# A change to a kernel

A Trainium2 kernel in Tile. Each change is traced through the code before it is run; then its result is given, and at the end why.

## The inputs

From the reference program:

~~~python
D_MODEL = 1024
BATCH = 1
SEQ = 1024
DEPTH = 1
PLE_DIM = 256
N_HEADS = 8
N_KV = 2
HPG = N_HEADS // N_KV
HEAD_DIM = 64
ROT_DIM = HEAD_DIM // 4
ROPE_THETA = 500000.0
CMP_BLOCK = 32
CMP_STRIDE = 16
CMP_HIDDEN = 128
SEL_BLOCK = 64
SEL_TOPK = 16
WINDOW = 512
Q_BLOCK = 128
CONV_CH = 512
CONV_WIDTH = 31
FFN_DIM = 2816
FFN_CONV_WIDTH = 3
EPS = 1e-6
NEG = -1e30
FORCED_SCORE = 1e6
ATT_W = N_HEADS * HEAD_DIM
KV_W = N_KV * HEAD_DIM
IN_COLS = ATT_W + 6 * KV_W + 3 * N_HEADS + 2 * CONV_CH + 2 * D_MODEL
kernel_name = "hybrid_nsa_conformer_convffn_block"
_first_inputs = setup_inputs
_narrow_inputs = setup_inputs
~~~

The reference program's inputs, by name, type and shape:

~~~text
x: float32 [1, 1024, 1024]
p: float32 [1, 1, 1024, 256]
positions: int32 [1, 1024]
norm_mix_g: float32 [1, 1024]
w_in: float32 [1, 1024, 4376]
pe_k: float32 [1, 32, 64]
pe_v: float32 [1, 32, 64]
cmp_k_w1: float32 [1, 2048, 128]
cmp_k_w2: float32 [1, 128, 64]
cmp_v_w1: float32 [1, 2048, 128]
cmp_v_w2: float32 [1, 128, 64]
conv_dw_w: float32 [1, 31, 1, 512]
conv_dw_b: float32 [1, 512]
conv_ln_g: float32 [1, 512]
conv_ln_b: float32 [1, 512]
w_a: float32 [1, 512, 1024]
w_b: float32 [1, 512, 1024]
w_o: float32 [1, 1024, 1024]
norm_ffn_g: float32 [1, 1024]
w_up: float32 [1, 1024, 5632]
ffn_dw_w: float32 [1, 3, 1, 5632]
ffn_dw_b: float32 [1, 5632]
w_down: float32 [1, 2816, 1024]
norm_ple_g: float32 [1, 1024]
w_ple_gate: float32 [1, 1024, 1024]
w_ple_proj: float32 [1, 256, 1024]
norm_final_g: float32 [1024]
~~~

## The kernel

This version passes the check below.

~~~python
from contextlib import ExitStack
import numpy as np
import concourse.bass as bass
import concourse.tile as tile
from concourse import mybir
from concourse._compat import with_exitstack
F32 = mybir.dt.float32
F32R = mybir.dt.float32r
BF16 = mybir.dt.bfloat16
I32 = mybir.dt.int32
AF = mybir.ActivationFunctionType
OP = mybir.AluOpType
AX = mybir.AxisListType
P = 128
T = 1024
D = 1024
KD = D // P
NCH = T // P
FFN = 2816
NF = FFN // P
CONV_CH = 512
CONV_W = 31
NEG = -1e30
EPS = 1e-6
N_CMP = 63
FG = 2
NGA = 4
C_Q, C_KC, C_VC, C_SEL, C_WIN, C_GLU, C_GA, C_GB = 0, 512, 640, 768, 1024, 1304, 2328, 3352
O_GMIX, O_GFFN, O_GPLE, O_GFIN = 0, 8, 16, 24
O_CW = 32
O_CB = O_CW + 4 * CONV_W
O_LG = O_CB + 4
O_LB = O_LG + 4
O_FW = O_LB + 4
O_FB = O_FW + 44 * 3
O_PEK = O_FB + 44
O_PEV = O_PEK + 16
N_PAR = O_PEV + 16
INV_FREQ = [500000.0 ** (-i / 16.0) for i in range(0, 16, 2)]
INV_FREQ = [float(np.float32(500000.0) ** (-np.float32(i) / np.float32(16))) for i in range(0, 16, 2)]
MAGIC = 12582912.0
TWO_PI = 2.0 * float(np.pi)
PI_1 = 6.28125
PI_2 = 2029.0 / 2.0 ** 20
PI_3 = TWO_PI - PI_1 - PI_2
@with_exitstack
def block_kernel(ctx, tc, xT, pT, pos, par_d, w_in, ck1, ck2, cv1, cv2, w_a, w_b, w_o, w_up, w_down,
                 w_pg, w_pp, outT):
    nc = tc.nc
    sb = ctx.enter_context(tc.tile_pool(name="sb", bufs=1))
    dr = ctx.enter_context(tc.tile_pool(name="dr", bufs=1, space=bass.MemoryType.DRAM))
    BUFS = {"sums": 3, "nm": 4, "rr": 3, "U": 16, "K": 4, "V": 4, "PS": 4, "PW": 4, "Q": 2, "PT": 2, "H": 4, "M": 4, "raw": 2, "wh": 2, "wl": 2}
    count = [0]
    def t(tag, shape, dt=F32):
        count[0] += 1
        return sb.tile(shape, dt, name=f"{tag}_{count[0]}", tag=tag, bufs=BUFS.get(tag, 1))
    PB = {}
    psum = [None, None]
    def psum_banks(**banks):
        if psum[0] is not None:
            psum[0].__exit__(None, None, None)
        psum[0] = tc.tile_pool(name="ps", bufs=1, space=bass.MemoryType.PSUM, reuse_waits="tile")
        psum[1] = psum[0].__enter__()
        PB.clear()
        PB.update(banks)
    def ps(tag, shape):
        count[0] += 1
        return psum[1].tile(shape, F32, name=f"ps{tag}_{count[0]}", tag="ps" + tag, bufs=PB[tag])
    psum_banks(A=2, PT=2, O=1, F=1)
    def f(ap):
        return ap.bitcast(F32)
    def split_w(raw, shape, hi_tag="wh", lo_tag="wl"):
        hi = t(hi_tag, shape, F32R)
        lo = t(lo_tag, shape, F32R)
        nc.scalar.activation(hi, raw, AF.Copy)
        nc.gpsimd.tensor_tensor(lo, raw, f(hi), op=OP.subtract)
        return hi, lo
    def load_w(src, shape, hi_tag="wh", lo_tag="wl", raw_tag="raw"):
        raw = t(raw_tag, shape)
        nc.sync.dma_start(raw, src)
        return split_w(raw, shape, hi_tag, lo_tag)
    def mm3(out, lh, ll, rh, rl, start, stop):
        nc.tensor.matmul(out, lh, rh, start=start, stop=False)
        nc.tensor.matmul(out, lh, rl, start=False, stop=False)
        nc.tensor.matmul(out, ll, rh, start=False, stop=stop)
    def wcols(w, c0, n, k0=0, k1=KD):
        return w[k0 * P:k1 * P, c0:c0 + n].rearrange("(k p) c -> p k c", p=P)
    par = sb.tile([P, N_PAR], F32, name="par")
    nc.sync.dma_start(par, par_d)
    ident = sb.tile([P, P], F32, name="ident")
    nc.gpsimd.memset(ident, 0.0)
    nc.gpsimd.affine_select(out=ident, in_=ident, pattern=[[-1, P]], compare_op=OP.not_equal, fill=1.0,
                            base=0, channel_multiplier=1)
    ones = sb.tile([P, 1], F32, name="ones")
    nc.vector.memset(ones, 1.0)
    Rs = sb.tile([P, T], F32, name="Rs")
    rT = sb.tile([P, NCH], F32, name="rT")
    rTs = sb.tile([P, NCH], F32, name="rTs")
    mhalf = sb.tile([P, NCH], F32, name="mhalf")
    nc.vector.memset(mhalf, -0.5)
    HALF = [slice(0, 512), slice(512, 1024)]
    def rstd(sq):
        pt = ps("F", [P, NCH])
        for c in range(NCH):
            nc.tensor.matmul(pt[:, c:c + 1], sq[c // 4][:, (c % 4) * P:(c % 4 + 1) * P], ones, start=True, stop=True)
        nc.vector.tensor_scalar(rT, pt, 1.0 / D, EPS, op0=OP.mult, op1=OP.add)
        nc.gpsimd.tensor_tensor(rT, rT, mhalf, op=OP.pow)
        for hf in range(2):
            pr = ps("PT", [P, 512])
            for c in range(4):
                cc = hf * 4 + c
                nc.tensor.matmul(pr[:, c * P:(c + 1) * P], rT[:, cc:cc + 1].to_broadcast([P, P]), ident,
                                 start=True, stop=True)
            nc.scalar.activation(Rs[:, HALF[hf]], pr, AF.Copy)
    def split_gain(j, src, goff, uh, ul):
        g = par[:, goff + j:goff + j + 1]
        nc.scalar.activation(uh, src, AF.Copy, scale=g)
        nc.vector.scalar_tensor_tensor(ul, src, g, f(uh), op0=OP.mult, op1=OP.subtract)
    def new_sq():
        return [t("PW", [P, 512]) for _ in range(2)]
    def add_sq(j, src, sq, eng):
        for hf in range(2):
            if j == 0:
                nc.scalar.activation(sq[hf], src[:, HALF[hf]], AF.Square)
            else:
                s = t("PW", [P, 512])
                nc.scalar.activation(s, src[:, HALF[hf]], AF.Square)
                eng.tensor_tensor(sq[hf], sq[hf], s, op=OP.add)
    uh = [t("U", [P, T], F32R) for _ in range(KD)]
    ul = [t("U", [P, T], F32R) for _ in range(KD)]
    sq = new_sq()
    xts = []
    w_first = load_w(wcols(w_in, C_GLU, P), [P, KD, P])
    for k in range(KD):
        xt = t("H" if k < 4 else "M", [P, T])
        nc.sync.dma_start(xt, xT[k * P:(k + 1) * P, :])
        split_gain(k, xt, O_GMIX, uh[k], ul[k])
        xts.append(xt)
    for k in range(KD):
        add_sq(k, xts[k], sq, nc.vector)
    rstd(sq)
    nc.vector.tensor_scalar(rTs, rT, 0.125, None, op0=OP.mult)
    rTh = sb.tile([P, NCH], F32, name="rTh")
    nc.vector.tensor_scalar(rTh, rT, 0.5, None, op0=OP.mult)
    scr = t("Q", [P, T])
    msk = sb.tile([P, 6, P], BF16, name="msk")
    nc.gpsimd.memset(scr, 0.0)
    nc.gpsimd.affine_select(out=scr[:, 0:P], in_=scr[:, 0:P], pattern=[[-1, P]], compare_op=OP.is_ge,
                            fill=NEG, base=0, channel_multiplier=1)
    nc.gpsimd.affine_select(out=scr[:, P:2 * P], in_=scr[:, P:2 * P], pattern=[[1, P]],
                            compare_op=OP.is_gt, fill=NEG, base=0, channel_multiplier=-1)
    cms = scr[:, 512:632]
    nc.gpsimd.affine_select(out=cms, in_=cms, pattern=[[-16, 120]], compare_op=OP.is_ge, fill=NEG,
                            base=16 * 56 - 31, channel_multiplier=1)
    nc.vector.memset(msk, 0.0)
    nc.vector.tensor_copy(msk[:, 5, :], scr[:, 0:P])
    nc.vector.tensor_copy(msk[:, 0, :], scr[:, P:2 * P])
    cmask = sb.tile([P, 120], BF16, name="cmask")
    nc.vector.tensor_copy(cmask, cms)
    valid = sb.tile([P, 1], F32, name="valid")
    nc.gpsimd.memset(valid, 1.0)
    nc.gpsimd.affine_select(out=valid, in_=valid, pattern=[[0, 1]], compare_op=OP.is_ge, fill=0.0,
                            base=-31, channel_multiplier=1)
    NP = NCH + 1
    posi = sb.tile([P, NP], I32, name="posi")
    nc.vector.memset(posi, 0)
    nc.sync.dma_start(posi[:, 0:NCH], bass.AP(tensor=pos.tensor, offset=pos.offset, ap=[[1, P], [P, NCH]]))
    nc.sync.dma_start(posi[0:N_CMP, NCH:NP],
                      bass.AP(tensor=pos.tensor, offset=pos.offset + 31, ap=[[16, N_CMP], [1, 1]]))
    posf = sb.tile([P, NP], F32, name="posf")
    nc.vector.tensor_copy(posf, posi)
    tg = t("PW", [P, 256])
    inv = tg[:, 0:8]
    for i in range(8):
        nc.vector.memset(inv[:, i:i + 1], INV_FREQ[i])
    cosT = sb.tile([P, NP, 8], F32, name="cosT")
    sinT = sb.tile([P, NP, 8], F32, name="sinT")
    ang = tg[:, 16:16 + NP * 8].rearrange("p (c i) -> p c i", i=8)
    kk = tg[:, 128:128 + NP * 8].rearrange("p (c i) -> p c i", i=8)
    nc.vector.tensor_tensor(ang, posf[:, :, None].to_broadcast([P, NP, 8]),
                            inv[:, None, :].to_broadcast([P, NP, 8]), op=OP.mult)
    nc.vector.tensor_scalar(kk, ang, 1.0 / TWO_PI, MAGIC, op0=OP.mult, op1=OP.add)
    nc.vector.tensor_scalar(kk, kk, -MAGIC, None, op0=OP.add)
    for cst in (PI_1, PI_2, PI_3):
        nc.vector.scalar_tensor_tensor(ang, kk, -cst, ang, op0=OP.mult, op1=OP.add)
    PIF = 3.1415925
    nc.vector.tensor_scalar(ang, ang, PIF, -PIF, op0=OP.min, op1=OP.max)
    nc.scalar.activation(sinT, ang, AF.Sin)
    nc.vector.tensor_scalar(ang, ang, TWO_PI / 4, None, op0=OP.add)
    nc.vector.tensor_scalar(kk, ang, PIF, -TWO_PI, op0=OP.is_gt, op1=OP.mult)
    nc.vector.tensor_tensor(ang, ang, kk, op=OP.add)
    nc.vector.tensor_scalar(ang, ang, PIF, -PIF, op0=OP.min, op1=OP.max)
    nc.scalar.activation(cosT, ang, AF.Sin)
    def rope(v, cos, sin, shape):
        n = int(np.prod(shape[1:]))
        tm = t("PW", [P, 4, 64])
        tm = [tm[:, i, :] for i in range(4)]
        def vw(a):
            a = a[:shape[0], :n]
            if len(shape) == 4:
                return a.rearrange("p (a b c) -> p a b c", b=shape[2], c=shape[3])
            if len(shape) == 3:
                return a.rearrange("p (a b) -> p a b", b=shape[2])
            return a
        tm = [vw(a) for a in tm]
        lo = (slice(None),) * (len(shape) - 1) + (slice(0, 8),)
        hi = (slice(None),) * (len(shape) - 1) + (slice(8, 16),)
        x1, x2 = v[lo], v[hi]
        e = nc.vector
        e.tensor_tensor(tm[0], x1, cos, op=OP.mult)
        e.tensor_tensor(tm[1], x2, sin, op=OP.mult)
        e.tensor_tensor(tm[2], x2, cos, op=OP.mult)
        e.tensor_tensor(tm[3], x1, sin, op=OP.mult)
        e.tensor_tensor(x1, tm[0], tm[1], op=OP.subtract)
        e.tensor_tensor(x2, tm[2], tm[3], op=OP.add)
    def z_tile(wh, wl, o=0):
        pz = ps("A", [P, T])
        for k in range(KD):
            for hf in range(2):
                s = slice(hf * 512, (hf + 1) * 512)
                mm3(pz[:, s], wh[:, k, o:o + P], wl[:, k, o:o + P], uh[k][:, s], ul[k][:, s],
                    k == 0, k == KD - 1)
        return pz
    pending = []
    def bg(n):
        for _ in range(min(n, len(pending))):
            pending.pop(0)()
    nc.vector.tensor_scalar(par[:, O_CW:O_CB], par[:, O_CW:O_CB], 0.5, None, op0=OP.mult)
    cw = par[:, O_CW:O_CB].rearrange("p (j k) -> p j k", k=CONV_W)
    acc = [None] * 4
    def conv_tap(j, y, tap):
        s = CONV_W - 1 - tap
        a = acc[j]
        w = cw[:, j, tap:tap + 1]
        if s == 0:
            nc.vector.tensor_scalar(a, y, w, par[:, O_CB + j:O_CB + j + 1], op0=OP.mult, op1=OP.add)
        else:
            nc.vector.scalar_tensor_tensor(a[:, s:], y[:, :T - s], w, a[:, s:], op0=OP.mult, op1=OP.add)
    def start_conv(j, y):
        acc[j] = t("H", [P, T])
        conv_tap(j, y, CONV_W - 1)
    for j in range(4):
        wa = w_first if j == 0 else load_w(wcols(w_in, C_GLU + j * P, P), [P, KD, P])
        pa = z_tile(*wa)
        ya = t("Q", [P, T])
        nc.vector.tensor_tensor(ya, pa, Rs, op=OP.mult)
        wb = load_w(wcols(w_in, C_GLU + 512 + j * P, P), [P, KD, P])
        pb = z_tile(*wb)
        yb = t("Q", [P, T])
        nc.vector.tensor_tensor(yb, pb, Rs, op=OP.mult)
        nc.scalar.activation(yb, yb, AF.Tanh, scale=0.5)
        y = t("PS", [P, T])
        nc.vector.scalar_tensor_tensor(y, yb, 1.0, ya, op0=OP.add, op1=OP.mult)
        pending.append(lambda j=j, y=y: start_conv(j, y))
        for tap in range(CONV_W - 2, -1, -1):
            pending.append(lambda j=j, y=y, tap=tap: conv_tap(j, y, tap))
    c_d = dr.tile([CONV_CH, T], F32, name="c_d")
    def ln_half(hf):
        nt = [t("PS", [P, 2, CONV_CH]) for _ in range(2)]
        st = []
        def one(c):
            n = nt[c // 2][:, c % 2, :]
            pt = ps("PT", [P, CONV_CH])
            for j in range(4):
                cc = hf * 4 + c
                nc.tensor.transpose(pt[:, j * P:(j + 1) * P], acc[j][:, cc * P:(cc + 1) * P], ident)
            nc.scalar.activation(n, pt, AF.Copy)
            s6 = t("s6", [P, 6])
            nc.vector.bn_stats(s6, n)
            mv = t("mv", [P, 2])
            nc.vector.bn_aggr(mv, s6)
            rs = t("lrs", [P, 1])
            nc.vector.tensor_scalar(rs, mv[:, 1:2], EPS, None, op0=OP.add)
            nc.gpsimd.tensor_tensor(rs, rs, mhalf[:, 0:1], op=OP.pow)
            nc.vector.tensor_scalar(n, n, mv[:, 0:1], rs, op0=OP.subtract, op1=OP.mult)
        def back(j):
            pt = ps("PT", [P, 512])
            for c in range(4):
                nc.tensor.transpose(pt[:, c * P:(c + 1) * P], nt[c // 2][:, c % 2, j * P:(j + 1) * P], ident)
            v = t("PW", [P, 512])
            nc.scalar.activation(v, pt, AF.Identity, scale=par[:, O_LG + j:O_LG + j + 1],
                                 bias=par[:, O_LB + j:O_LB + j + 1])
            th = t("PW", [P, 512])
            nc.scalar.activation(th, v, AF.Tanh, scale=0.5)
            nc.vector.scalar_tensor_tensor(v, th, 1.0, v, op0=OP.add, op1=OP.mult)
            nc.sync.dma_start(c_d[j * P:(j + 1) * P, hf * 512:(hf + 1) * 512], v)
        for c in range(4):
            pending.append(lambda c=c: one(c))
        for j in range(4):
            pending.append(lambda j=j: back(j))
    ln_half(0)
    ln_half(1)
    ga_d = dr.tile([D, T], F32, name="ga_d")
    gb_d = dr.tile([D, T], F32, name="gb_d")
    for j in range(NGA):
        pz = z_tile(*load_w(wcols(w_in, C_GA + j * P, P), [P, KD, P]))
        g_t = t("Q", [P, T])
        nc.vector.tensor_tensor(g_t, pz, Rs, op=OP.mult)
        nc.scalar.activation(g_t, g_t, AF.Tanh, scale=0.5)
        nc.sync.dma_start(ga_d[j * P:(j + 1) * P, :], g_t)
    kcmp = sb.tile([P, 2, 64], F32R, name="kcmp")
    vcmp = sb.tile([64, 2, P], F32R, name="vcmp")
    def compress(col0, w1, w2, ope, is_k):
        pz = z_tile(*load_w(wcols(w_in, col0, P), [P, KD, P]))
        zr = t("Q", [P, T])
        nc.vector.tensor_tensor(zr, pz, Rs, op=OP.mult)
        zv = zr.rearrange("p (m two) -> p two m", two=2)
        x32 = t("Q", [P, 2, 512])
        for pr in range(2):
            for g in range(2):
                nc.scalar.activation(x32[pr * 64:(pr + 1) * 64, g, :], zv[g * 64:(g + 1) * 64, pr, :], AF.Copy)
        xh, xl = split_w(x32, [P, 2, 512], "M", "M")
        w1v = w1.rearrange("(j p) h -> p j h", p=P)
        kt = t("K", [P, 1024])
        pacc = kt[:, 0:128]
        h1 = kt[:, 128:254].rearrange("p (n g) -> p n g", g=2)
        s = kt[:, 256:382].rearrange("p (n g) -> p n g", g=2)
        w2t = kt[:, 384:448]
        kv = kt[0:64, 512:640].rearrange("p (g d) -> p g d", d=64)
        kd = kt[0:64, 640:896].rearrange("p (g a d) -> p g a d", a=2, d=64)
        phid = ps("O", [P, N_CMP, 2])
        for h8 in range(2):
            raw = t("raw", [P, 8, P])
            nc.sync.dma_start(raw, w1v[:, h8 * 8:(h8 + 1) * 8, :])
            hi, lo = split_w(raw, [P, 8, P], "V", "V")
            prod = t("PT", [P, 8, P])
            pe = par[:, ope + h8 * 8:ope + h8 * 8 + 8]
            nc.gpsimd.tensor_tensor(prod, raw, pe[:, :, None].to_broadcast([P, 8, P]), op=OP.mult)
            nc.vector.tensor_reduce(kt[:, 896:1024] if h8 else pacc, prod.rearrange("p j h -> p h j"), AX.X, OP.add)
            for j in range(8):
                jj = h8 * 8 + j
                def mv(x):
                    return x[:, :, jj:jj + 8 * (N_CMP - 1) + 1:8].rearrange("p g n -> p n g")
                mm3(phid, hi[:, j, :], lo[:, j, :], mv(xh), mv(xl), jj == 0, jj == 15)
        pbias = ps("F", [P, 1])
        nc.tensor.matmul(pbias, pacc, ones, start=True, stop=False)
        nc.tensor.matmul(pbias, kt[:, 896:1024], ones, start=False, stop=True)
        bias = t("cbias", [P, 1])
        nc.vector.tensor_copy(bias, pbias)
        nc.scalar.activation(h1, phid, AF.Identity, bias=bias)
        nc.vector.tensor_tensor(s, h1, h1, op=OP.mult)
        nc.vector.tensor_scalar(s, s, 0.044715, 1.0, op0=OP.mult, op1=OP.add)
        nc.vector.tensor_tensor(s, s, h1, op=OP.mult)
        nc.scalar.activation(s, s, AF.Tanh, scale=float(np.sqrt(2.0 / np.pi)))
        nc.vector.scalar_tensor_tensor(h1, s, 1.0, h1, op0=OP.add, op1=OP.mult)
        nc.sync.dma_start(w2t, w2)
        po = ps("F", [64, 2, 64])
        for g in range(2):
            nc.tensor.matmul(po[0:N_CMP, g, :], h1[:, :, g], w2t, start=True, stop=True)
        nc.vector.memset(kv, 0.0)
        nc.scalar.activation(kv[0:N_CMP], po[0:N_CMP], AF.Copy, scale=0.5)
        if is_k:
            rope(kv[:, :, 0:16], cosT[0:64, NCH:NP, :].to_broadcast([64, 2, 8]),
                 sinT[0:64, NCH:NP, :].to_broadcast([64, 2, 8]), [64, 2, 8])
            pk = ps("F", [P, 2, 64])
            nc.vector.tensor_copy(kd, kv[:, :, None, :].to_broadcast([64, 2, 2, 64]))
            for g in range(2):
                nc.tensor.transpose(pk[:, g, :], kd[:, g].rearrange("p a d -> p (a d)"), ident[0:64, 0:64])
            nc.scalar.activation(kcmp, pk, AF.Copy)
            nc.vector.tensor_tensor(kcmp[64:P], pk[64:P], f(kcmp[64:P]), op=OP.subtract)
        else:
            nc.scalar.activation(vcmp[:, :, 0:64], kv, AF.Copy)
            nc.vector.tensor_tensor(vcmp[:, :, 64:P], kv, f(vcmp[:, :, 0:64]), op=OP.subtract)
    compress(C_KC, ck1, ck2, O_PEK, True)
    compress(C_VC, cv1, cv2, O_PEV, False)
    gates = sb.tile([P, NCH, 24], F32, name="gates")
    def token_cols(c0, n, tags, evac):
        hs = [load_w(wcols(w_in, c0, n, h * 4, h * 4 + 4), [P, 4, n], *tags) for h in range(2)]
        for c in range(NCH):
            pz = ps("F" if c % 2 else "O", [P, n])
            for k in range(KD):
                wh, wl = hs[k // 4]
                cs = slice(c * P, (c + 1) * P)
                mm3(pz, uh[k][:, cs], ul[k][:, cs], wh[:, k % 4, :], wl[:, k % 4, :], k == 0, k == KD - 1)
            evac(c, pz)
    kst, vst = {}, {}
    def kv_branch(br, c0, n, tags):
        zt = [t("M", [P, 4, 256]) for _ in range(2)]
        for g in range(2):
            kst[br, g] = t("K", [P, T], F32R)
        def evac(c, pz):
            z = zt[c // 4]
            nc.scalar.activation(z[:, c % 4, :], pz[:, 0:256], AF.Copy, scale=rT[:, c:c + 1])
            if n > 256:
                nc.scalar.activation(gates[:, c, :], pz[:, 256:n], AF.Tanh, scale=rTh[:, c:c + 1])
            if c % 4 != 3:
                return
            h4 = c // 4
            kview = z[:, :, 0:P].rearrange("p c (g d) -> p c g d", d=64)[:, :, :, 0:16]
            cs = slice(h4 * 4, h4 * 4 + 4)
            rope(kview, cosT[:, cs, None, :].to_broadcast([P, 4, 2, 8]),
                 sinT[:, cs, None, :].to_broadcast([P, 4, 2, 8]), [P, 4, 2, 8])
            vst[br, h4] = v = t("V", [P, 4, 2, P], F32R)
            vz = z[:, :, P:256].rearrange("p c (g d) -> p c g d", d=64)
            nc.scalar.activation(v[:, :, :, 0:64], vz, AF.Copy)
            nc.gpsimd.tensor_tensor(v[:, :, :, 64:P], vz, f(v[:, :, :, 0:64]), op=OP.subtract)
            for g in range(2):
                kd = t("PW", [P, 4, 2, 64])
                for a in range(2):
                    nc.scalar.activation(kd[:, :, a, :], z[:, :, g * 64:(g + 1) * 64], AF.Copy)
                pk = ps("PT", [P, 512])
                for i in range(4):
                    nc.tensor.transpose(pk[:, i * P:(i + 1) * P], kd[:, i].rearrange("p a d -> p (a d)"), ident)
                dst = kst[br, g][:, h4 * 512:(h4 + 1) * 512]
                nc.scalar.activation(dst, pk, AF.Copy)
                nc.vector.tensor_tensor(dst[64:P], pk[64:P], f(dst[64:P]), op=OP.subtract)
        token_cols(c0, n, tags, evac)
    kv_branch("win", C_WIN, 280, ("wh", "wl"))
    kv_branch("sel", C_SEL, 256, ("Q", "PT"))
    nc.vector.tensor_scalar(gates, gates, 0.5, 0.5, op0=OP.mult, op1=OP.add)
    q_d = dr.tile([2, T, 256], F32, name="q_d")
    for g in range(2):
        def evac_q(c, pz, g=g):
            z = t("M", [P, 4, 64])
            nc.scalar.activation(z, pz, AF.Copy, scale=rTs[:, c:c + 1])
            rope(z[:, :, 0:16], cosT[:, c, None, :].to_broadcast([P, 4, 8]),
                 sinT[:, c, None, :].to_broadcast([P, 4, 8]), [P, 4, 8])
            nc.sync.dma_start(q_d[g, c * P:(c + 1) * P, :], z)
        token_cols(C_Q + g * 256, 256, (("wh", "wl"), ("Q", "PT"))[g], evac_q)
    bg(len(pending))
    psum_banks(S=2, PT=3, O=2, F=1)
    nc.vector.tensor_scalar(gates[:, 0, 0:8], gates[:, 0, 0:8], valid, None, op0=OP.mult)
    oT = [t("H", [P, T]) for _ in range(4)]
    jobs = [(c, g, pair) for c in range(NCH) for g in range(2) for pair in range(2)]
    quota = [26, 24, 20, 16, 16, 15, 15, 12]
    delayed = {}
    clock = [0]
    def later(n, fn):
        delayed.setdefault(clock[0] + n, []).append(fn)
    def tick():
        for fn in delayed.pop(clock[0], []):
            fn()
        clock[0] += 1
    def gate_matmuls():
        tiles = [(C_GA, j, ga_d) for j in range(NGA, KD)] + [(C_GB, j, gb_d) for j in range(KD)]
        nxt = load_w(wcols(w_in, tiles[0][0] + tiles[0][1] * P, P), [P, KD, P])
        for n, (_, j, dst) in enumerate(tiles):
            w = nxt
            for hf in range(2):
                if hf == 0 and n + 1 < len(tiles):
                    jn = tiles[n + 1][0] + tiles[n + 1][1] * P
                    nxt = load_w(wcols(w_in, jn, P), [P, KD, P])
                pz = ps("F", [P, 512])
                s = slice(hf * 512, (hf + 1) * 512)
                for k in range(KD):
                    for i, (wa, ua) in enumerate(((w[0], uh), (w[0], ul), (w[1], uh))):
                        nc.tensor.matmul(pz, wa[:, k, :], ua[k][:, s], start=k == 0 and i == 0,
                                         stop=k == KD - 1 and i == 2)
                        if not (k == KD - 1 and i == 2):
                            yield
                def out(j=j, s=s, pz=pz, dst=dst):
                    g_t = t("M", [P, 512])
                    nc.vector.tensor_tensor(g_t, pz, Rs[:, s], op=OP.mult)
                    def out2():
                        nc.scalar.activation(g_t, g_t, AF.Tanh, scale=0.5)
                        nc.sync.dma_start(dst[j * P:(j + 1) * P, s], g_t)
                    later(1, out2)
                out()
                yield
    filler = gate_matmuls()
    def blocks_of(br, c):
        lo = 0 if br == "sel" or c < 4 else c - 4
        return list(range(lo, c + 1))
    def runs_of(br, c):
        bl = blocks_of(br, c)
        n = len(bl)
        if br == "win" and n == 5:
            return [(bl[0], 2, 0, 0), (bl[2], 3, 2 * P, 3)]
        if n <= 4:
            return [(bl[0], n, 0, 6 - n)]
        n0 = (n + 1) // 2
        return [(bl[0], n0, 0, 1), (bl[n0], n - n0, n0 * P, 6 - n + n0)]
    Qs, probs, pOs, pcs = {}, {}, {}, {}
    mrow = msk.rearrange("p a b -> p (a b)")
    def q_load(c, g):
        qr = t("M", [P, 4, 2, 64])
        qv = q_d[g, c * P:(c + 1) * P, :].rearrange("p (h d) -> p h d", d=64)
        for a in range(2):
            nc.sync.dma_start(qr[:, :, a, :], qv)
        Qs[c, g] = qr
    def q_prep(c, g):
        qr = Qs[c, g]
        pq = ps("PT", [P, 4, P])
        for h in range(4):
            nc.tensor.transpose(pq[:, h, :], qr[:, h].rearrange("p a d -> p (a d)"), ident)
        Q = Qs[c, g] = t("Q", [P, 4, 2, P], F32R)
        nc.scalar.activation(Q[:, :, 0, :], pq, AF.Copy)
        nc.vector.tensor_tensor(Q[:, :, 1, :], pq, f(Q[:, :, 0, :]), op=OP.subtract)
    def score_steps(c, g, pair):
        steps = []
        for b, br in ((1, "sel"), (2, "win")):
            runs = runs_of(br, c)
            W = len(blocks_of(br, c)) * P
            st = {}
            def step(a, r, br=br, b=b, runs=runs, W=W, st=st):
                Q, K = Qs[c, g], kst[br, g]
                h = 2 * pair + a
                if r == 0:
                    if a == 0:
                        st["sums"] = t("sums", [P, 2])
                    st["p"] = probs[c, g, br, h] = t("PS", [P, T]) if br == "sel" else t("PW", [P, 640])
                    st["nm"] = t("nm", [P, 2])
                p, nm, sums = st["p"], st["nm"], st["sums"]
                i0, n, o, m0 = runs[r]
                pS = ps("S", [P, 512])
                for v in range(2):
                    nc.tensor.matmul(pS[:, :n * P], Q[:, h, v, :], K[:, i0 * P:(i0 + n) * P], start=v == 0,
                                     stop=v == 1)
                nc.vector.tensor_tensor_reduce(out=p[:, o:o + n * P], in0=pS[:, :n * P],
                                               in1=mrow[:, m0 * P:(m0 + n) * P], scale=-1.0,
                                               scalar=nm[:, 0:1] if r else 3e38, op0=OP.add, op1=OP.min,
                                               accum_out=nm[:, r:r + 1])
                if r + 1 < len(runs):
                    return
                def ex():
                    nc.scalar.activation(p[:, :W], p[:, :W], AF.Exp, bias=nm[:, r:r + 1], scale=-1.0,
                                         accum_out=sums[:, a:a + 1])
                later(1, ex)
                if a == 1:
                    def norm():
                        rr = t("rr", [P, 2])
                        nc.vector.reciprocal(rr, sums)
                        for x in range(2):
                            y = probs[c, g, br, 2 * pair + x]
                            i = b * 8 + g * 4 + 2 * pair + x
                            nc.gpsimd.tensor_scalar(y[:, :W], y[:, :W], rr[:, x:x + 1], gates[:, c, i:i + 1],
                                                    op0=OP.mult, op1=OP.mult)
                    later(2, norm)
            for a in range(2):
                for r in range(len(runs)):
                    steps.append(lambda a=a, r=r, step=step: step(a, r))
        return steps
    def cmp_scores(c, g):
        Q = Qs[c, g]
        pS = ps("S", [P, 4, 64])
        for h in range(4):
            for v in range(2):
                nc.tensor.matmul(pS[:, h, :], Q[:, h, v, :], kcmp[:, g, :], start=v == 0, stop=v == 1)
        p = pcs[c, g] = t("M", [P, 4, 64])
        nm = t("nmc", [P, 4])
        sums = t("sumc", [P, 4])
        nc.vector.tensor_tensor(p, pS, cmask[:, None, 56 - 8 * c:120 - 8 * c].to_broadcast([P, 4, 64]), op=OP.add)
        nc.vector.tensor_reduce(nm, p, AX.X, OP.max)
        nc.gpsimd.tensor_tensor(p, p, nm[:, :, None].to_broadcast([P, 4, 64]), op=OP.subtract)
        def b1():
            nc.scalar.activation(p, p, AF.Exp)
        def b2():
            nc.vector.tensor_reduce(sums, p, AX.X, OP.add)
            rr = t("rrc", [P, 4])
            nc.vector.reciprocal(rr, sums)
            for h in range(4):
                nc.gpsimd.tensor_scalar(p[:, h, :], p[:, h, :], rr[:, h:h + 1],
                                        gates[:, c, g * 4 + h:g * 4 + h + 1], op0=OP.mult, op1=OP.mult)
        later(1, b1)
        later(2, b2)
    def cmp_out(c, g):
        pc = pcs[c, g]
        pT_ = ps("PT", [P, 4, P])
        for h in range(4):
            nc.tensor.transpose(pT_[0:64, h, :], pc[:, h, :], ident)
        pt = t("PT", [P, 2, 4, P], F32R)
        nc.scalar.activation(pt[0:64, 0], pT_[0:64], AF.Copy)
        nc.vector.tensor_tensor(pt[0:64, 1], pT_[0:64], f(pt[0:64, 0]), op=OP.subtract)
        def pv():
            pO = pOs[c, g] = ps("O", [P, 4, P])
            for a in range(2):
                nc.tensor.matmul(pO, vcmp[:, g, :], pt[0:64, a], start=a == 0, stop=False, skip_group_check=True)
        later(1, pv)
    def out_steps(c, g, pair):
        todo = [(br, i, kb) for br in ("sel", "win") for i, kb in enumerate(blocks_of(br, c))]
        cols = slice(2 * pair, 2 * pair + 2)
        def step(n):
            two = todo[n:n + 2]
            m = len(two)
            last = n + 2 >= len(todo)
            pT_ = ps("PT", [P, 2, 2, P])
            for x, (br, i, kb) in enumerate(two):
                for a in range(2):
                    nc.tensor.transpose(pT_[:, x, a, :], probs[c, g, br, 2 * pair + a][:, i * P:(i + 1) * P], ident)
            pt = t("PT", [P, 2, 2, 2, P], F32R)
            nc.scalar.activation(pt[:, 0, :m], pT_[:, :m], AF.Copy)
            def rest():
                nc.vector.tensor_tensor(pt[:, 1, :m], pT_[:, :m], f(pt[:, 0, :m]), op=OP.subtract)
            def pv():
                pO = pOs[c, g]
                for x, (br, i, kb) in enumerate(two):
                    for a in range(2):
                        nc.tensor.matmul(pO[:, cols], vst[br, kb // 4][:, kb % 4, g, :], pt[:, a, x], start=False,
                                         stop=last and x == m - 1 and a == 1, skip_group_check=True)
                if last and pair == 1:
                    later(1, lambda: flush(c, g))
            later(1, pv)
            return rest
        return [lambda n=n: step(n) for n in range(0, len(todo), 2)]
    def flush(c, g):
        pO = pOs[c, g]
        tm = t("M", [64, 4, P])
        nc.scalar.activation(tm, pO[64:P], AF.Copy)
        def add():
            for par_ in range(2):
                for hh in range(2):
                    h = 2 * hh + par_
                    nc.vector.tensor_tensor(oT[2 * g + hh][par_ * 64:(par_ + 1) * 64, c * P:(c + 1) * P],
                                            pO[0:64, h, :], tm[:, h, :], op=OP.add)
        later(1, add)
    with tc.manual_schedule(engines={nc.tensor.engine, nc.scalar.engine, nc.vector.engine, nc.gpsimd.engine}):
        q_load(0, 0)
        q_load(0, 1)
        q_prep(0, 0)
        for i in range(-1, len(jobs)):
            outs = out_steps(*jobs[i]) if i >= 0 else []
            sc = score_steps(*jobs[i + 1]) if i + 1 < len(jobs) else []
            n = max(len(outs) + (i >= 0 and jobs[i][2] == 0), len(sc), 4)
            fill = quota[jobs[max(i, 0)][0]] if i >= 0 else 0
            if i >= 0 and i + 1 == len(jobs):
                fill = 400
            for s in range(n):
                rest = None
                k = s - (n - len(outs))
                if i >= 0 and s == 0 and jobs[i][2] == 0:
                    cmp_out(*jobs[i][:2])
                if 0 <= k < len(outs):
                    rest = outs[k]()
                if s < len(sc):
                    sc[s]()
                if rest is not None:
                    rest()
                if i + 1 < len(jobs) and s == n // 2 - 1 and jobs[i + 1][2] == 0:
                    cmp_scores(*jobs[i + 1][:2])
                if i + 2 < len(jobs) and s == n - 2 and jobs[i + 2][2] == 0:
                    q_prep(*jobs[i + 2][:2])
                if i + 4 < len(jobs) and s == n - 1 and jobs[i + 4][2] == 0:
                    q_load(*jobs[i + 4][:2])
                tick()
                for _ in range(fill * (s + 1) // n - fill * s // n):
                    next(filler, None)
        while delayed:
            tick()
    psum_banks(A=2, PT=2, O=1, F=1)
    tb = []
    ch, cl = [], []
    for j in range(4):
        cr = t("M", [P, T])
        nc.sync.dma_start(cr, c_d[j * P:(j + 1) * P, :])
        hi, lo = t("U", [P, T], F32R), t("U", [P, T], F32R)
        nc.scalar.activation(hi, cr, AF.Copy, scale=0.5)
        nc.vector.scalar_tensor_tensor(lo, cr, 0.5, f(hi), op0=OP.mult, op1=OP.subtract)
        ch.append(hi)
        cl.append(lo)
    def half_k(wd, j, xh, xl, w):
        pz = ps("A", [P, T])
        o = (j % 2) * P
        for k in range(4):
            for hf in range(2):
                s = slice(hf * 512, (hf + 1) * 512)
                mm3(pz[:, s], w[0][:, k, o:o + P], w[1][:, k, o:o + P], xh[k][:, s], xl[k][:, s], k == 0, k == 3)
        return pz
    for j in range(KD):
        if j % 2 == 0:
            w = load_w(wcols(w_b, j * P, 256, 0, 4), [P, 4, 256])
        pz = half_k(w_b, j, ch, cl, w)
        g_t = t("M", [P, T])
        nc.sync.dma_start(g_t, gb_d[j * P:(j + 1) * P, :])
        b = t("U", [P, T])
        nc.vector.scalar_tensor_tensor(b, g_t, 1.0, pz, op0=OP.add, op1=OP.mult)
        tb.append(b)
    oh, ol = [], []
    for k in range(4):
        hi, lo = t("K", [P, T], F32R), t("V", [P, T], F32R)
        nc.scalar.activation(hi, oT[k], AF.Copy)
        nc.vector.tensor_tensor(lo, oT[k], f(hi), op=OP.subtract)
        oh.append(hi)
        ol.append(lo)
    mtags = ["PS"] * 4 + ["Q"] * 2 + ["PT"] * 2 + ["U"] * 8
    mh, ml = [], []
    for j in range(KD):
        if j % 2 == 0:
            w = load_w(wcols(w_a, j * P, 256, 0, 4), [P, 4, 256])
        pz = half_k(w_a, j, oh, ol, w)
        g_t = t("M", [P, T])
        nc.sync.dma_start(g_t, ga_d[j * P:(j + 1) * P, :])
        nc.vector.scalar_tensor_tensor(g_t, g_t, 1.0, pz, op0=OP.add, op1=OP.mult)
        nc.gpsimd.tensor_tensor(g_t, g_t, tb[j], op=OP.add)
        hi, lo = t(mtags[2 * j], [P, T], F32R), t(mtags[2 * j + 1], [P, T], F32R)
        nc.scalar.activation(hi, g_t, AF.Copy, scale=0.5)
        nc.vector.scalar_tensor_tensor(lo, g_t, 0.5, f(hi), op0=OP.mult, op1=OP.subtract)
        mh.append(hi)
        ml.append(lo)
    h = []
    vh, vl = [], []
    u2tags = ["K"] * 4 + ["V"] * 4 + ["U"] * 8
    sq2 = new_sq()
    for j in range(KD):
        w = load_w(wcols(w_o, j * P, P), [P, KD, P])
        ht = t("H" if j < 4 else "M", [P, T])
        nc.sync.dma_start(ht, xT[j * P:(j + 1) * P, :])
        pz = ps("A", [P, T])
        for k in range(KD):
            for hf in range(2):
                s = slice(hf * 512, (hf + 1) * 512)
                mm3(pz[:, s], w[0][:, k, :], w[1][:, k, :], mh[k][:, s], ml[k][:, s], k == 0, k == KD - 1)
        nc.vector.tensor_tensor(ht, ht, pz, op=OP.add)
        h.append(ht)
        hi, lo = t(u2tags[2 * j], [P, T], F32R), t(u2tags[2 * j + 1], [P, T], F32R)
        split_gain(j, ht, O_GFFN, hi, lo)
        add_sq(j, ht, sq2, nc.gpsimd)
        vh.append(hi)
        vl.append(lo)
    rstd(sq2)
    def up_tile(cc):
        w = load_w(wcols(w_up, cc * P, P), [P, KD, P])
        pz = ps("A", [P, T])
        for k in range(KD):
            for hf in range(2):
                s = slice(hf * 512, (hf + 1) * 512)
                mm3(pz[:, s], w[0][:, k, :], w[1][:, k, :], vh[k][:, s], vl[k][:, s], k == 0, k == KD - 1)
        zr = t("U", [P, T])
        nc.vector.tensor_tensor(zr, pz, Rs, op=OP.mult)
        a = t("U", [P, T])
        fw = par[:, O_FW + 3 * cc:O_FW + 3 * cc + 3]
        nc.scalar.activation(a, zr, AF.Identity, scale=fw[:, 2:3], bias=par[:, O_FB + cc:O_FB + cc + 1])
        nc.vector.scalar_tensor_tensor(a[:, 1:], zr[:, :T - 1], fw[:, 1:2], a[:, 1:], op0=OP.mult, op1=OP.add)
        nc.vector.scalar_tensor_tensor(a[:, 2:], zr[:, :T - 2], fw[:, 0:1], a[:, 2:], op0=OP.mult, op1=OP.add)
        return a
    def up_pair(c, tag):
        a = up_tile(c)
        g_t = up_tile(NF + c)
        th = t("U", [P, T])
        nc.scalar.activation(th, g_t, AF.Tanh, scale=0.5)
        nc.vector.scalar_tensor_tensor(a, th, 1.0, a, op0=OP.add, op1=OP.mult)
        nc.gpsimd.tensor_tensor(a, a, g_t, op=OP.mult)
        hi, lo = t(tag, [P, T], F32R), t(tag, [P, T], F32R)
        nc.scalar.activation(hi, a, AF.Copy, scale=0.5)
        nc.vector.scalar_tensor_tensor(lo, a, 0.5, f(hi), op0=OP.mult, op1=OP.subtract)
        return hi, lo
    def down_group(cs, fs):
        ws = [load_w(w_down[c * P:(c + 1) * P, :], [P, D], "Q", "PT") for c in cs]
        for j in range(KD):
            for hf in range(2):
                s = slice(hf * 512, (hf + 1) * 512)
                pd = ps("O" if hf else "PT", [P, 512])
                for i in range(len(cs)):
                    js = slice(j * P, (j + 1) * P)
                    mm3(pd, ws[i][0][:, js], ws[i][1][:, js], fs[i][0][:, s], fs[i][1][:, s], i == 0,
                        i == len(cs) - 1)
                nc.vector.tensor_tensor(h[j][:, s], h[j][:, s], pd, op=OP.add)
    prev = None
    for g0 in range(0, NF, FG):
        cs = list(range(g0, min(g0 + FG, NF)))
        fs = [up_pair(c, "PS" if (g0 // FG) % 2 else "U") for c in cs]
        if prev is not None:
            down_group(*prev)
        prev = (cs, fs)
    down_group(*prev)
    ph, pl = [], []
    for k in range(2):
        raw = t("raw", [P, T])
        nc.sync.dma_start(raw, pT[k * P:(k + 1) * P, :])
        hi, lo = split_w(raw, [P, T], "PS", "PS")
        ph.append(hi)
        pl.append(lo)
    sq3 = new_sq()
    vh, vl = [], []
    for j in range(KD):
        hi, lo = t(u2tags[2 * j], [P, T], F32R), t(u2tags[2 * j + 1], [P, T], F32R)
        split_gain(j, h[j], O_GPLE, hi, lo)
        add_sq(j, h[j], sq3, nc.gpsimd)
        vh.append(hi)
        vl.append(lo)
    rstd(sq3)
    sq4 = new_sq()
    for j in range(KD):
        if j % 4 == 0:
            wp = load_w(wcols(w_pp, j * P, 512, 0, 2), [P, 2, 512], "Q", "PT")
        w = load_w(wcols(w_pg, j * P, P), [P, KD, P])
        pz = ps("A", [P, T])
        for k in range(KD):
            for hf in range(2):
                s = slice(hf * 512, (hf + 1) * 512)
                mm3(pz[:, s], w[0][:, k, :], w[1][:, k, :], vh[k][:, s], vl[k][:, s], k == 0, k == KD - 1)
        g_t = t("U", [P, T])
        nc.vector.tensor_tensor(g_t, pz, Rs, op=OP.mult)
        nc.scalar.activation(g_t, g_t, AF.Tanh, scale=0.5)
        for hf in range(2):
            s = slice(hf * 512, (hf + 1) * 512)
            pp = ps("O" if hf else "PT", [P, 512])
            o = (j % 4) * P
            for k in range(2):
                mm3(pp, wp[0][:, k, o:o + P], wp[1][:, k, o:o + P], ph[k][:, s], pl[k][:, s], k == 0, k == 1)
            nc.vector.scalar_tensor_tensor(g_t[:, s], g_t[:, s], 1.0, pp, op0=OP.add, op1=OP.mult)
        nc.vector.scalar_tensor_tensor(h[j], g_t, 0.5, h[j], op0=OP.mult, op1=OP.add)
        add_sq(j, h[j], sq4, nc.vector)
    rstd(sq4)
    psum[0].__exit__(None, None, None)
    for j in range(KD):
        nc.vector.scalar_tensor_tensor(h[j], h[j], par[:, O_GFIN + j:O_GFIN + j + 1], Rs, op0=OP.mult,
                                       op1=OP.mult)
        nc.sync.dma_start(outT[j * P:(j + 1) * P, :], h[j])
def kernel(x, p, positions, norm_mix_g, w_in, pe_k, pe_v, cmp_k_w1, cmp_k_w2, cmp_v_w1, cmp_v_w2, conv_dw_w,
           conv_dw_b, conv_ln_g, conv_ln_b, w_a, w_b, w_o, norm_ffn_g, w_up, ffn_dw_w, ffn_dw_b, w_down,
           norm_ple_g, w_ple_gate, w_ple_proj, norm_final_g):
    import concourse.bacc as _bacc
    from concourse.bass_utils import run_bass_kernel_spmd as _run
    def cols(v):
        return np.asarray(v).reshape(-1, P).T
    def taps(w, k):
        w = np.asarray(w).reshape(k, -1, P)
        return w.transpose(2, 1, 0).reshape(P, -1)
    packed = np.concatenate([
        cols(norm_mix_g[0]), cols(norm_ffn_g[0]), cols(norm_ple_g[0]), cols(norm_final_g),
        taps(conv_dw_w[0], CONV_W), cols(conv_dw_b[0]), cols(conv_ln_g[0]), cols(conv_ln_b[0]),
        taps(ffn_dw_w[0], 3), cols(ffn_dw_b[0]), cols(pe_k[0]), cols(pe_v[0])], axis=1)
    ins = [("xT", np.asarray(x)[0].T), ("pT", np.asarray(p)[0, 0].T), ("pos", np.asarray(positions)[0]),
           ("par", packed), ("w_in", w_in[0]), ("ck1", cmp_k_w1[0]), ("ck2", cmp_k_w2[0]),
           ("cv1", cmp_v_w1[0]), ("cv2", cmp_v_w2[0]), ("w_a", w_a[0]), ("w_b", w_b[0]), ("w_o", w_o[0]),
           ("w_up", w_up[0]), ("w_down", w_down[0]), ("w_pg", w_ple_gate[0]), ("w_pp", w_ple_proj[0])]
    nc = _bacc.Bacc("TRN2", target_bir_lowering=False, num_devices=1)
    arrays, args = {}, []
    for name, a in ins:
        a = np.ascontiguousarray(a)
        arrays[f"in_{name}"] = a
        args.append(nc.dram_tensor(f"in_{name}", a.shape, mybir.dt.from_np(a.dtype), kind="ExternalInput").ap())
    args.append(nc.dram_tensor("outT", (D, T), F32, kind="ExternalOutput").ap())
    with tile.TileContext(nc) as tc:
        block_kernel(tc, *args)
    r = _run(nc, [arrays], core_ids=[0])
    return np.ascontiguousarray(r.results[0]["outT"].T)[None]
~~~

## The check

Each version is built for the chip and then run in the instruction-level simulator with its race detector on. The run must end, and the outputs must be finite and agree with the reference within bounds. A version can fail by a data race, a semaphore race, a deadlock, NaN or inf, wrong values, a read of memory that it has not written, or a refusal by the build. The simulator fills memory that was never written with NaN and refuses most reads of bytes that still belong to an earlier tile. Tile gives a tile its slot at its first write; tiles of one tag take their slots in the order in which the code first writes them, while other ready work may be reordered; a deadlock over slots is found when the kernel is built.

## Change 1, to the kernel above

~~~diff
--- before.py
+++ after.py
@@ -228,6 +228,7 @@
     nc.vector.tensor_scalar(par[:, O_CW:O_CB], par[:, O_CW:O_CB], 0.5, None, op0=OP.mult)
     cw = par[:, O_CW:O_CB].rearrange("p (j k) -> p j k", k=CONV_W)
     acc = [None] * 4
+    conv_y = []
     def conv_tap(j, y, tap):
         s = CONV_W - 1 - tap
         a = acc[j]
@@ -251,9 +252,7 @@
         nc.scalar.activation(yb, yb, AF.Tanh, scale=0.5)
         y = t("PS", [P, T])
         nc.vector.scalar_tensor_tensor(y, yb, 1.0, ya, op0=OP.add, op1=OP.mult)
-        pending.append(lambda j=j, y=y: start_conv(j, y))
-        for tap in range(CONV_W - 2, -1, -1):
-            pending.append(lambda j=j, y=y, tap=tap: conv_tap(j, y, tap))
+        conv_y.append(y)
     c_d = dr.tile([CONV_CH, T], F32, name="c_d")
     def ln_half(hf):
         nt = [t("PS", [P, 2, CONV_CH]) for _ in range(2)]
@@ -300,41 +299,41 @@
         nc.sync.dma_start(ga_d[j * P:(j + 1) * P, :], g_t)
     kcmp = sb.tile([P, 2, 64], F32R, name="kcmp")
     vcmp = sb.tile([64, 2, P], F32R, name="vcmp")
-    def compress(col0, w1, w2, ope, is_k):
+    def compress_in(col0):
         pz = z_tile(*load_w(wcols(w_in, col0, P), [P, KD, P]))
         zr = t("Q", [P, T])
         nc.vector.tensor_tensor(zr, pz, Rs, op=OP.mult)
         zv = zr.rearrange("p (m two) -> p two m", two=2)
-        x32 = t("Q", [P, 2, 512])
+        x32 = t("M", [P, 2, 512])
         for pr in range(2):
             for g in range(2):
                 nc.scalar.activation(x32[pr * 64:(pr + 1) * 64, g, :], zv[g * 64:(g + 1) * 64, pr, :], AF.Copy)
-        xh, xl = split_w(x32, [P, 2, 512], "M", "M")
+        return x32
+    def compress(x32, tag, w1, w2, ope, is_k):
+        xh, xl = split_w(x32, [P, 2, 512], tag, tag)
         w1v = w1.rearrange("(j p) h -> p j h", p=P)
-        kt = t("K", [P, 1024])
+        kt = t("M", [P, 1024])
         pacc = kt[:, 0:128]
         h1 = kt[:, 128:254].rearrange("p (n g) -> p n g", g=2)
         s = kt[:, 256:382].rearrange("p (n g) -> p n g", g=2)
         w2t = kt[:, 384:448]
         kv = kt[0:64, 512:640].rearrange("p (g d) -> p g d", d=64)
         kd = kt[0:64, 640:896].rearrange("p (g a d) -> p g a d", a=2, d=64)
+        pbias = ps("F", [P, 1])
         phid = ps("O", [P, N_CMP, 2])
-        for h8 in range(2):
-            raw = t("raw", [P, 8, P])
-            nc.sync.dma_start(raw, w1v[:, h8 * 8:(h8 + 1) * 8, :])
-            hi, lo = split_w(raw, [P, 8, P], "V", "V")
-            prod = t("PT", [P, 8, P])
-            pe = par[:, ope + h8 * 8:ope + h8 * 8 + 8]
-            nc.gpsimd.tensor_tensor(prod, raw, pe[:, :, None].to_broadcast([P, 8, P]), op=OP.mult)
-            nc.vector.tensor_reduce(kt[:, 896:1024] if h8 else pacc, prod.rearrange("p j h -> p h j"), AX.X, OP.add)
-            for j in range(8):
-                jj = h8 * 8 + j
+        for q4 in range(4):
+            raw = t("raw", [P, 4, P])
+            nc.sync.dma_start(raw, w1v[:, q4 * 4:(q4 + 1) * 4, :])
+            hi, lo = split_w(raw, [P, 4, P], "PW", "PW")
+            pe = par[:, ope + q4 * 4:ope + q4 * 4 + 4]
+            nc.gpsimd.tensor_tensor(raw, raw, pe[:, :, None].to_broadcast([P, 4, P]), op=OP.mult)
+            nc.vector.tensor_reduce(pacc, raw.rearrange("p j h -> p h j"), AX.X, OP.add)
+            nc.tensor.matmul(pbias, pacc, ones, start=q4 == 0, stop=q4 == 3)
+            for j in range(4):
+                jj = q4 * 4 + j
                 def mv(x):
                     return x[:, :, jj:jj + 8 * (N_CMP - 1) + 1:8].rearrange("p g n -> p n g")
                 mm3(phid, hi[:, j, :], lo[:, j, :], mv(xh), mv(xl), jj == 0, jj == 15)
-        pbias = ps("F", [P, 1])
-        nc.tensor.matmul(pbias, pacc, ones, start=True, stop=False)
-        nc.tensor.matmul(pbias, kt[:, 896:1024], ones, start=False, stop=True)
         bias = t("cbias", [P, 1])
         nc.vector.tensor_copy(bias, pbias)
         nc.scalar.activation(h1, phid, AF.Identity, bias=bias)
@@ -361,10 +360,14 @@
         else:
             nc.scalar.activation(vcmp[:, :, 0:64], kv, AF.Copy)
             nc.vector.tensor_tensor(vcmp[:, :, 64:P], kv, f(vcmp[:, :, 0:64]), op=OP.subtract)
-    compress(C_KC, ck1, ck2, O_PEK, True)
-    compress(C_VC, cv1, cv2, O_PEV, False)
+    xk = compress_in(C_KC)
+    xv = compress_in(C_VC)
+    for j in range(4):
+        start_conv(j, conv_y[j])
+        for tap in range(CONV_W - 2, -1, -1):
+            conv_tap(j, conv_y[j], tap)
     gates = sb.tile([P, NCH, 24], F32, name="gates")
-    def token_cols(c0, n, tags, evac):
+    def token_cols(c0, n, tags, evac, nbg=0):
         hs = [load_w(wcols(w_in, c0, n, h * 4, h * 4 + 4), [P, 4, n], *tags) for h in range(2)]
         for c in range(NCH):
             pz = ps("F" if c % 2 else "O", [P, n])
@@ -373,6 +376,7 @@
                 cs = slice(c * P, (c + 1) * P)
                 mm3(pz, uh[k][:, cs], ul[k][:, cs], wh[:, k % 4, :], wl[:, k % 4, :], k == 0, k == KD - 1)
             evac(c, pz)
+            bg(nbg)
     kst, vst = {}, {}
     def kv_branch(br, c0, n, tags):
         zt = [t("M", [P, 4, 256]) for _ in range(2)]
@@ -416,7 +420,10 @@
             rope(z[:, :, 0:16], cosT[:, c, None, :].to_broadcast([P, 4, 8]),
                  sinT[:, c, None, :].to_broadcast([P, 4, 8]), [P, 4, 8])
             nc.sync.dma_start(q_d[g, c * P:(c + 1) * P, :], z)
-        token_cols(C_Q + g * 256, 256, (("wh", "wl"), ("Q", "PT"))[g], evac_q)
+        token_cols(C_Q + g * 256, 256, ("wh", "wl"), evac_q, 1)
+        if g == 0:
+            compress(xk, "Q", ck1, ck2, O_PEK, True)
+            compress(xv, "PT", cv1, cv2, O_PEV, False)
     bg(len(pending))
     psum_banks(S=2, PT=3, O=2, F=1)
     nc.vector.tensor_scalar(gates[:, 0, 0:8], gates[:, 0, 0:8], valid, None, op0=OP.mult)
@@ -456,7 +463,7 @@
                         nc.sync.dma_start(dst[j * P:(j + 1) * P, s], g_t)
                     later(1, out2)
                 out()
-                yield
+                yield True
     filler = gate_matmuls()
     def blocks_of(br, c):
         lo = 0 if br == "sel" or c < 4 else c - 4
@@ -607,6 +614,7 @@
         q_load(0, 0)
         q_load(0, 1)
         q_prep(0, 0)
+        goal = done = 0
         for i in range(-1, len(jobs)):
             outs = out_steps(*jobs[i]) if i >= 0 else []
             sc = score_steps(*jobs[i + 1]) if i + 1 < len(jobs) else []
@@ -625,15 +633,18 @@
                     sc[s]()
                 if rest is not None:
                     rest()
-                if i + 1 < len(jobs) and s == n // 2 - 1 and jobs[i + 1][2] == 0:
+                if i + 1 < len(jobs) and s == 0 and jobs[i + 1][2] == 0:
                     cmp_scores(*jobs[i + 1][:2])
                 if i + 2 < len(jobs) and s == n - 2 and jobs[i + 2][2] == 0:
                     q_prep(*jobs[i + 2][:2])
                 if i + 4 < len(jobs) and s == n - 1 and jobs[i + 4][2] == 0:
                     q_load(*jobs[i + 4][:2])
                 tick()
-                for _ in range(fill * (s + 1) // n - fill * s // n):
-                    next(filler, None)
+                goal += fill / n
+                while done < goal:
+                    done += 1
+                    if next(filler, None):
+                        break
         while delayed:
             tick()
     psum_banks(A=2, PT=2, O=1, F=1)
~~~

### Trace

**Step 1, the hunks in order.**
- `conv_y = []` is new. The GLU loop appends `y` (tag PS) where it used to queue conv closures.
- `compress` is split. `compress_in` writes `x32` in tag M. `compress` now takes its `xh, xl` tag ("Q" or "PT") and puts `kt` in M.
- The w1 loop becomes four quarters of `[P, 4, P]`, with `hi, lo` in PW, the product in place in `raw`, and `pbias` (bank F) accumulated beside `phid` (bank O).
- Two `compress_in` calls come next, then the whole convolution is emitted directly.
- `token_cols` gains `nbg` and calls `bg(nbg)`.
- Both q calls use ("wh","wl") and nbg 1. The compress calls follow g = 0.
- The filler's last yield per half tile gives True.
- `goal`/`done` replace the per-step quota.
- `cmp_scores` moves to `s == 0`.

**Step 2, convolution data.** Is `acc[j]` set before a closure reads it? `pending` now holds only the `ln_half` entries: 4 `one` and 4 `back` per half, 16 in all. No `bg` with a positive count runs before the q calls, because `kv_branch` uses nbg 0 and `min(0, ...)` pops nothing. The direct loop sets `acc[0..3]` first. For tap 30, s = 0 and `tensor_scalar(a, y, w, ...)` writes all 1024 columns. Tap 29 has s = 1, and tap 0 has s = 30 and updates `a[:, 30:]`. Each tap appears once, so the sum is the same.

H has four slots. `xts[0..3]` end at `add_sq`, the accumulators take them, and `oT` is first written in `flush`, after the last `one`. PS holds four `y` until the taps end, then two `nt` for half 0 and two for half 1. Nothing later is needed to release an earlier slot.

**Step 3, background calls.** In g = 0, c = 0..3 pops `one(0..3)` and c = 4..7 pops `back(0..3)`. In g = 1 the same happens for half 1. `back` reads all four chunks of `nt`, and all four were emitted earlier. These use PSUM tag PT, while the q columns use O and F. PW has at most the rope tile, `v` and `th` live, against four. The closing `bg(len(pending))` finds an empty list, and all `c_d` writes precede its reads.

**Step 4, slots of M across the long lives.** Can `xk` and `xv` starve the branches? The first writes go xk, xv, win zt0, win zt1, sel zt0, sel zt1, then the q tiles. At win c = 4 the live set is xk, xv, zt1 and a zt0 whose last readers are emitted at c = 3. At sel c = 0 a win tile is free in the same way. The q part holds xk, xv and one or two `z`. `compress(xk, ...)` then reads xk in the split and takes `kt`: xk, xv and kt make three at most. For the V pass it is xv, the old kt and the new kt. Every slot wait looks backward in the code, so no cycle forms.

**Step 5, Q, PT, K, V, wh.** K holds four `kst` and V holds four `vst` by the time `compress` runs, so the old tags would have been occupied; the new code uses neither. Q holds the hi weights of the sel branch until its last matmul, then `xh, xl` of the K pass: two of two. PT does the same for the V pass. Both q calls load two wh and two wl tiles, which matches two slots each. The second call's first write waits on the first call's matmuls, all earlier.

No tag's largest shape grows: Q, PT, M and raw stay at 1024 elements, and 512 in PW is below its 640.

**Step 6, the quarter loop.** Trip q4 = 0: the DMA fills `raw` rows j = 0..3, `activation(hi, raw)` and the subtraction read it, then gpsimd multiplies `raw` by `par[:, ope:ope+4]` in place. Is the multiply able to overtake the readers? Both readers are recorded accesses of the same tile, and Tile tracks the write after them. Output and input addresses are equal, element for element. All operands are in SBUF, legal for gpsimd.

`tensor_reduce` writes `pacc` whole, [P, 128]. The matmul gives `[P, 1]` with start true only at q4 = 0. At q4 = 2, `pacc` is overwritten after the q4 = 1 matmul by the tracked hazard. q4 = 3 covers w1 blocks 12..15 and stops. All sixteen blocks are summed, as before.

For `phid`, jj = 0 starts and jj = 15 stops; the last slice is 15:512:8, giving 63 columns inside 512. PW holds two tiles per quarter, so two quarters fit.

**Step 7, two open groups.** `pbias` and `phid` are open together. The Trainium skill's PSUM page says a starting matmul clears written bits over its whole bank and quadrants. Here F and O are different PSUM tags, and each tile is padded to a bank. A=2 takes four banks, PT two, O one, F one: eight, all distinct. `po` reuses F only after `tensor_copy(bias, pbias)`, on which it depends through `h1`. `pk` follows the read of `po`.

**Step 8, the rest of `kt`.** `h1`, `s`, `w2t`, `kv` and `kd` keep separate column ranges and are written before they are read. Columns 896:1024 are now unwritten, and no line reads them. `kcmp` and `vcmp` are finished before the attention part.

**Step 9, does the filler finish?** Twelve tiles times two halves times 24 yields is 576. The quotas sum to 144, times four jobs is 576; the last job's 12 becomes 400. So the goal before i = 31 is 564. A break leaves a deficit that stays in `goal - done` and is made up on later steps, so `done` catches up. The True at 552 falls before that and is absorbed. At i = 31, n = 7 and the goal rises by about 57 in step 0: twelve calls reach the True at 576, where the final `out()` has already run. Later calls return None and the count still ends. A later `tick()` of the same job runs `out2`.

**Step 10, `cmp_scores` at s = 0.** Is `Qs` ready? For i = -1, `q_prep(0, 0)` comes just before. For odd i, `q_prep(*jobs[i + 2])` ran in iteration i-1 at n-2. Its `b1` is emitted at s = 1 and `b2` at s = 2, and n is at least 4, so the gated probabilities precede `cmp_out` at the next s = 0.

In S, the tile follows `sc[0]()`, whose reader is already emitted. M under the manual order: one `qr` (two only at the start), one `pc`, one `g_t` whose DMA comes two ticks on, and `tm` in even iterations at s = 1, after `cmp_out` has read `pc`. That is at most four. `nmc`, `sumc` and `rrc` have one slot each and are reused two iterations later.

**Step 11, weighing.** No place traced leads to a fault. The riskiest new access is the single reused `pacc` with the bias group held open across the phid matmuls. It is closed by `start=q4 == 0, stop=q4 == 3` in bank F and Tile's tracking of the overwrite. Next is M's occupancy by `xk` and `xv`, closed by the count in step 4. The forecast is that the version passes; the remaining doubt is a slot cycle in the build.

Verdict before the run: it passes the check (chance of passing: 88 in 100).

### Result

The version passed the check.

## Why change 1 passed

A near version deadlocked:

~~~text
DeadlockException: Deadlock detected!
Tile raw_259_2233 (needed by I-2234, InstDMACopy from kernel.py::326) is waiting for a slot of tag 'raw' of pool 'sb' (bufs=2); all of that tag's slots are held by raw_253_2191, raw_256_2212.
Tile K_250_2188 (needed by I-2287, InstMemset from kernel.py::349) is waiting for a slot of tag 'K' of pool 'sb' (bufs=4); all of that tag's slots are held by K_132_1216, K_133_1217, K_162_1508, K_163_1509.
Tile psPT_337_2744 (needed by I-2745, InstMatmult from kernel.py::278) is waiting for a slot of tag 'psPT' of pool 'ps' (bufs=2); all of that tag's slots are held by psPT_325_2652, psPT_331_2698.
[cut]
~~~

From that version to this one:

~~~diff
--- before.py
+++ after.py
@@ -313,5 +313,5 @@
         xh, xl = split_w(x32, [P, 2, 512], tag, tag)
         w1v = w1.rearrange("(j p) h -> p j h", p=P)
-        kt = t("K", [P, 1024])
+        kt = t("M", [P, 1024])
         pacc = kt[:, 0:128]
         h1 = kt[:, 128:254].rearrange("p (n g) -> p n g", g=2)
~~~

The easiest place to break is the scratch tile `kt` of `compress`. In the earlier kernel `kt = t("K", [P, 1024])` was safe because both `compress` calls ran before `kv_branch` filled tag K. The change moves them behind `if g == 0:`, after both branches have written `kst[br, g] = t("K", [P, T], F32R)`. Tag K has four slots, and those four tiles are read in the attention part, long after `compress`.

The near version kept `kt` in K. Its message shows K_250_2188 waiting while all four slots are held by K_132_1216, K_133_1217, K_162_1508 and K_163_1509, which are likely the win and sel `kst` tiles. The waits on `raw` and `psPT` likely follow: `raw` is released only after `nc.vector.tensor_reduce(pacc, ...)`, which writes into `kt`.

`kt = t("M", [P, 1024])` is the only differing line. M also has four slots. After the g = 0 queries the long-lived holders are `xk` and `xv`, and the `z` tiles end with their DMA, so `kt` finds a slot. The rule, that a tile waits for a slot while all of its tag's slots are held, is shown by the message.

On a chip. No chip run of this version is shown, and a pass in the simulator leaves that open.

The trace in hindsight. The forecast was right. Steps 4 and 5 decided it: step 5 notes that "K holds four `kst`" when `compress` runs, so the old tag would have been full, and step 4 counts at most three long-lived M tiles, `xk`, `xv` and `kt`. The near version's deadlock confirms the first count and the pass agrees with the second. Recounted, the filler has 12 × 2 × 24 = 576 yields, 564 is the goal before the last job, and n = 7 there. One count in step 5 is false: `raw` does not stay at 1024 elements, because the win branch loads `[P, 4, 280]` through `load_w`, which is 1120 elements. That size is the same before and after the change, so its conclusion that no tag's largest shape grows still holds. The result settles the doubt left in step 11, a slot cycle in the build. No step rested on left-out lines.

To carry over. When a helper is moved past code that fills a tag with long-lived tiles, recount the slots of every tag the helper uses at its new place, and check that no needed slot is held by a tile whose last reader comes later.
